# A change to a kernel

A Trainium2 kernel in Tile. Each change is traced through the code before it is run; then its result is given, and at the end why.

## The inputs

From the reference program:

~~~python
D_MODEL = 1024
BATCH = 1
SEQ = 512
DEPTH = 1
PLE_DIM = 256
D_POOL = 512
POOL_WINDOWS = (2, 4, 8, 16)
N_POOL_GROUPS = len(POOL_WINDOWS)
POOL_GROUP = D_POOL // N_POOL_GROUPS
D_ATTN = D_MODEL - D_POOL
N_HEADS = 8
HEAD_DIM = D_ATTN // N_HEADS
MOBA_BLOCK = 256
MOBA_TOPK = 3
Q_CHUNK = 32
NUM_BUCKETS = 32
MAX_DISTANCE = 128
D_FF = 2816
CONV_WIDTH = 3
EPS = 1e-6
D_IN = D_POOL + 3 * D_ATTN
kernel_name = "hybrid_pool_moba_convffn_block"
_drawn_inputs = setup_inputs
def setup_inputs(seed: int = 0) -> dict:
    key = jax.random.key(seed)
    ks = jax.random.split(key, 20)
    f32 = jnp.float32
    nrm = lambda k, shape, s: jax.random.normal(k, shape, f32) * s
    gain = lambda k: 1.0 + nrm(k, (DEPTH, D_MODEL), 0.05)
    return {
        "x": nrm(ks[0], (BATCH, SEQ, D_MODEL), 1.0),
        "p": nrm(ks[1], (DEPTH, BATCH, SEQ, PLE_DIM), 1.0),
        "rel_bias": nrm(ks[2], (NUM_BUCKETS, N_HEADS), 0.5),
        "g_mix_pre": gain(ks[3]),
        "g_mix_post": gain(ks[4]),
        "g_ffn_pre": gain(ks[5]),
        "g_ffn_post": gain(ks[6]),
        "w_in": nrm(ks[7], (DEPTH, D_MODEL, D_IN), D_MODEL ** -0.5),
        "w_pool": nrm(ks[8], (DEPTH, N_POOL_GROUPS, POOL_GROUP, POOL_GROUP), POOL_GROUP ** -0.5),
        "pool_scale": 1.0 + nrm(ks[9], (DEPTH, D_POOL), 0.1),
        "w_out": nrm(ks[10], (DEPTH, D_MODEL, D_MODEL), D_MODEL ** -0.5),
        "w_up": nrm(ks[11], (DEPTH, D_MODEL, 2 * D_FF), D_MODEL ** -0.5),
        "conv_w": nrm(ks[12], (DEPTH, CONV_WIDTH, D_FF), CONV_WIDTH ** -0.5),
        "conv_b": nrm(ks[13], (DEPTH, D_FF), 0.02),
        "w_down": nrm(ks[14], (DEPTH, D_FF, D_MODEL), D_FF ** -0.5),
        "w_ple": nrm(ks[15], (DEPTH, PLE_DIM, D_MODEL), PLE_DIM ** -0.5),
        "w_ple_gate": nrm(ks[16], (DEPTH, D_MODEL, D_MODEL), D_MODEL ** -0.5),
    }
def setup_inputs(seed=0):
    import zlib
    import numpy as np
    out = dict(_drawn_inputs(seed))
    spreads = {}
    factors = {'conv_b': 5.198}
    for name, (base, spread) in spreads.items():
        noise = np.random.default_rng([zlib.crc32(name.encode()), seed]).standard_normal(out[name].shape)
        drawn = base * np.exp(spread * noise) if base else spread * noise
        out[name] = __import__('jax').numpy.asarray(drawn.astype(out[name].dtype))
    for name, factor in factors.items():
        out[name] = (out[name] * factor).astype(out[name].dtype)
    return out
~~~

## The kernel

This version passes the check below.

~~~python
import math
from contextlib import ExitStack
import numpy as np
import concourse.bass as bass
import concourse.tile as tile
from concourse import mybir
from concourse._compat import with_exitstack
from concourse.masks import make_identity
F32 = mybir.dt.float32
F32R = mybir.dt.float32r
AF = mybir.ActivationFunctionType
ALU = mybir.AluOpType
PSUM = bass.MemoryType.PSUM
DRAM = bass.MemoryType.DRAM
P = 128
S = 512
D = 1024
NT = S // P
KD = D // P
PLE = 256
H = 8
DH = 64
FF = 2816
NF = FF // P
EPS = 1e-6
VW = 640
MASKED = 3.0e38
GELU_C = math.sqrt(2.0 / math.pi)
GELU_A = 0.044715
class _Weights:
    RAW, PAIRS = 2, 6
    def __init__(self, nc, pool):
        self.nc, self.pool = nc, pool
        self.chunks, self.raw, self.pairs = [], {}, {}
        self.loaded = self.split = self.used = 0
    def cols(self, w, col):
        self.chunks.append((w[:, col:col + 256].rearrange("(k p) c -> p k c", p=P), 2))
    def rows(self, w, k0, n, col, width):
        src = w[k0 * P:(k0 + n) * P, col:col + width]
        self.chunks.append((src.rearrange("(k p) c -> p k c", p=P), 1))
    def load(self, between=None):
        c = self.loaded
        src, _ = self.chunks[c]
        raw = self.pool.tile([P, 2048], F32, tag="raw", name=f"raw{c}", bufs=self.RAW)
        self.raw[c] = raw.rearrange("p (a b) -> p a b", a=src.shape[1])
        n = 2 if c < 2 else 1
        step = src.shape[1] // n
        for i in range(n):
            part = slice(i * step, (i + 1) * step)
            self.nc.sync.dma_start(self.raw[c][:, part, :], src[:, part, :])
            if between is not None:
                between(i)
        self.loaded += 1
    def ahead(self, n):
        while self.split < min(self.used + n, 2 * len(self.chunks)):
            c, s = divmod(self.split, 2)
            while self.loaded <= c:
                self.load()
            raw, axis = self.raw[c], self.chunks[c][1]
            half = raw.shape[axis] // 2
            part = slice(s * half, (s + 1) * half)
            view = raw[:, part, :] if axis == 1 else raw[:, :, part]
            pair = []
            for kind in "hl":
                t = self.pool.tile([P, 1024], F32R, tag="w" + kind, name=f"w{kind}{self.split}", bufs=self.PAIRS)
                pair.append(t.rearrange("p (a b) -> p a b", a=view.shape[1]))
            self.nc.scalar.copy(pair[0], view)
            self.nc.vector.tensor_sub(pair[1], view, pair[0].bitcast(F32))
            self.pairs[self.split] = pair
            self.split += 1
            if s == 1:
                del self.raw[c]
                while self.loaded < min(c + 1 + self.RAW, len(self.chunks)):
                    self.load()
    def take(self):
        self.ahead(1)
        self.used += 1
        return self.pairs.pop(self.used - 1)
@with_exitstack
def hybrid_layer(ctx, tc, x, p, rel_bias, g_mix_pre, g_mix_post, g_ffn_pre, g_ffn_post, w_in, w_pool,
                 pool_scale, w_out, w_up, conv_w, conv_b, w_down, w_ple, w_ple_gate, onehot, out):
    nc = tc.nc
    act, dve, pool, pe, sp = nc.scalar, nc.vector, nc.gpsimd, nc.tensor, nc.sync
    const = ctx.enter_context(tc.tile_pool(name="const", bufs=1))
    small = ctx.enter_context(tc.tile_pool(name="small", bufs=6))
    keep = ctx.enter_context(tc.tile_pool(name="keep", bufs=1))
    wts = ctx.enter_context(tc.tile_pool(name="wts", bufs=1))
    psum = ctx.enter_context(tc.tile_pool(name="psum", bufs=1, space=PSUM))
    dram = ctx.enter_context(tc.tile_pool(name="dram", bufs=1, space=DRAM))
    banks = {"mm": 2, "s": 3, "pt": 3}
    def bank(name, tag="mm"):
        return psum.tile([P, 512], F32, tag=tag, name=name, bufs=banks[tag])
    W = _Weights(nc, wts)
    for k0 in (0, 4):
        W.rows(w_in, k0, 4, 1536, 512)
    W.cols(w_in, 512)
    W.cols(w_in, 1024)
    W.cols(w_in, 0)
    W.cols(w_in, 768)
    W.cols(w_in, 1280)
    W.cols(w_in, 256)
    for n in range(2):
        for k0 in (0, 4):
            W.rows(w_out, k0, 4, 512 * n, 512)
    for fb in range(NF // 2):
        W.cols(w_up, 256 * fb)
        W.cols(w_up, FF + 256 * fb)
        if fb == 0:
            W.rows(w_ple, 0, 2, 0, D)
    for _ in range(2):
        for fb in range(NF // 2):
            W.rows(w_down, 2 * fb, 2, 0, D)
    for n in range(2):
        for k0 in (0, 4):
            W.rows(w_ple_gate, k0, 4, 512 * n, 512)
    def mm3(o, st, mv, first, last):
        pe.matmul(o, st[1], mv[0], start=first, stop=False)
        pe.matmul(o, st[0], mv[1], start=False, stop=False)
        pe.matmul(o, st[0], mv[0], start=False, stop=last)
    def split(pair, src):
        act.copy(pair[0], src)
        dve.tensor_sub(pair[1], src, pair[0].bitcast(F32))
    ident = const.tile([P, P], F32, name="ident")
    make_identity(nc, ident)
    mhalf = const.tile([P, 1], F32, name="mhalf")
    pool.memset(mhalf, -0.5)
    def gains(pl, g, name):
        t = pl.tile([P, D], F32, name=name)
        sp.dma_start(t, bass.AP(tensor=g.tensor, offset=g.offset, ap=[[0, P], [1, D]]))
        return t
    def mean_square(src, junk, name):
        ms = small.tile([P, 1], F32, tag="ms", name=name)
        act.activation(junk, src, AF.Square, scale=D ** -0.5, accum_out=ms)
        return ms
    def rstd_of(ms, name, add=EPS):
        r = small.tile([P, 1], F32, tag="rstd", name=name)
        pool.tensor_scalar(r, ms, add, None, op0=ALU.add)
        pool.tensor_tensor(out=r, in0=r, in1=mhalf, op=ALU.pow)
        return r
    hT = [keep.tile([P, NT, KD, P], F32R, name=f"hT{i}") for i in range(2)]
    def put_transposed(t, src, tag):
        for c in range(2):
            ps = bank(f"tr{t}_{c}", tag)
            for k in range(4):
                pe.transpose(ps[:, k * P:(k + 1) * P], src[:, (4 * c + k) * P:(4 * c + k + 1) * P], ident)
            split([q[:, t, 4 * c:4 * c + 4] for q in hT], ps.rearrange("p (k q) -> p k q", k=4))
    def h_moving(k, half=None):
        part = slice(0, NT) if half is None else slice(2 * half, 2 * half + 2)
        return [q[:, part, k, :] for q in hT]
    def h_stationary(t, k):
        return [q[:, t, k, :] for q in hT]
    def token_product(o, t, subs, ks, first, last, st):
        for k in ks:
            mm3(o, st(t, k), [q[:, k % 2, :] for q in subs[k // 2]], first and k == ks[0], last and k == ks[-1])
    ph1 = ExitStack()
    yt_pool = ph1.enter_context(tc.tile_pool(name="yt", bufs=1, side="right"))
    yT = [yt_pool.tile([P, KD, S], F32R, name=f"yT{i}") for i in range(2)]
    at = ExitStack()
    ap_ = at.enter_context(tc.tile_pool(name="attn", bufs=1, reuse_waits="tile"))
    V = ap_.tile([P, NT, H // 2, 2, 2, DH], F32R, name="V")
    T = ap_.tile([P, H, S], F32, name="T")
    early_ctx = ExitStack()
    early = early_ctx.enter_context(tc.tile_pool(name="early", bufs=1))
    ones = early.tile([1, P], F32, name="ones")
    pool.memset(ones, 1.0)
    g_row = early.tile([1, D], F32, name="g_row")
    xs = [early.tile([P, D], F32, name=f"xa{t}") for t in range(NT)]
    def load_x(t):
        sp.dma_start(xs[t], x[t * P:(t + 1) * P, :])
    sp.dma_start(g_row, bass.AP(tensor=g_mix_pre.tensor, offset=g_mix_pre.offset, ap=[[0, 1], [1, D]]))
    load_x(0)
    W.load(lambda i: load_x(1) if i == 1 else None)
    W.load(lambda i: load_x(2) if i == 1 else None)
    load_x(3)
    oh = early.tile([32, VW], F32, name="oh")
    sp.dma_start(oh, onehot)
    rb = early.tile([32, H], F32, name="rb")
    sp.dma_start(rb, rel_bias)
    g_ps = [bank(f"g_pre{c}", "s") for c in range(2)]
    for c in range(2):
        pe.matmul(g_ps[c], ones, g_row[:, c * 512:(c + 1) * 512], start=True, stop=True)
    hn = {}
    def first_norm(t):
        hn[t] = early.tile([P, D], F32, tag="hn", name=f"hn{t}", bufs=2)
        r = rstd_of(mean_square(xs[t], hn[t], f"msx{t}"), f"rx{t}")
        for c in range(2):
            part = slice(c * 512, (c + 1) * 512)
            dve.scalar_tensor_tensor(hn[t][:, part], xs[t][:, part], r, g_ps[c], op0=ALU.mult, op1=ALU.mult)
    vps = {}
    def keep_values(t):
        v = vps[t].rearrange("p (g e d) -> p g e d", e=2, d=DH)
        for e in range(2):
            split((V[:, t, :, e, e, :], V[:, t, :, e, 1 - e, :]), v[:, :, e, :])
    def value_part(t, ks, first, last):
        if first:
            vps[t] = bank(f"v{t}")
        token_product(vps[t], t, vsub, ks, first, last, h_stationary)
    vsub = []
    first_norm(0)
    W.ahead(1)
    put_transposed(0, hn[0], "pt")
    W.ahead(2)
    first_norm(1)
    vsub += [W.take() for _ in range(2)]
    value_part(0, range(4), True, False)
    vsub += [W.take() for _ in range(2)]
    put_transposed(1, hn[1], "pt")
    value_part(0, range(4, KD), False, True)
    first_norm(2)
    keep_values(0)
    put_transposed(2, hn[2], "pt")
    value_part(1, range(KD), True, True)
    first_norm(3)
    put_transposed(3, hn[3], "pt")
    W.ahead(2)
    keep_values(1)
    value_part(2, range(KD), True, True)
    keep_values(2)
    value_part(3, range(KD), True, True)
    keep_values(3)
    vb = early.tile([H, VW], F32, name="vb")
    for c in range(2):
        ps = bank(f"vb{c}", "s")
        pe.matmul(ps[:H, :VW // 2], rb, oh[:, c * VW // 2:(c + 1) * VW // 2], start=True, stop=True)
        act.mul(vb[:, c * VW // 2:(c + 1) * VW // 2], ps[:H, :VW // 2], -1.0)
    dve.memset(vb[:, S:], MASKED)
    scr = dram.tile([H, P, VW], F32, name="scr")
    sp.dma_start(scr, vb[:, None, :].to_broadcast([H, P, VW]))
    sp.dma_start(T, bass.AP(tensor=scr.tensor, offset=scr.offset + 127, ap=[[VW - 1, P], [P * VW, H], [1, S]]))
    early_ctx.close()
    ap2 = at.enter_context(tc.tile_pool(name="attn2", bufs=1, reuse_waits="tile"))
    wpool = ap2.tile([P, S], F32, tag="d", name="wpool", bufs=1).rearrange("p (g d) -> p g d", g=4)
    sp.dma_start(wpool, w_pool.rearrange("g c d -> c g d"))
    wp = [ap2.tile([P, 4, P], F32R, name=f"wp{i}") for i in range(2)]
    pscale = ap2.tile([P, 4], F32, name="pscale")
    with nc.allow_non_contiguous_dma(reason="512 values"):
        sp.dma_start(pscale, pool_scale.rearrange("(g p) -> p g", p=P))
    inv_count = ap2.tile([P, 16], F32, name="inv_count")
    pool.iota(inv_count, pattern=[[1, 16]], base=1, channel_multiplier=0, allow_small_or_imprecise_dtypes=True)
    dve.reciprocal(inv_count, inv_count)
    ub = [ap2.tile([P, 16 + S], F32, name=f"u{i}") for i in range(3)]
    for u in ub:
        pool.memset(u[:, :16], 0.0)
    def project(name, tag="mm"):
        w = W.take()
        ps = bank(name, tag)
        for k in range(KD):
            mm3(ps, [q[:, k, :] for q in w], h_moving(k), k == 0, k == KD - 1)
        W.ahead(3)
        return ps
    qT, kT, L = {}, {}, {}
    def query(hp):
        ps = project(f"q{hp}")
        qT[hp] = ap2.tile([P, S], F32, tag="qT", name=f"qT{hp}", bufs=2)
        act.mul(qT[hp], ps, -(DH ** -0.5))
    def key(hp):
        ps = project(f"k{hp}")
        kT[hp] = ap2.tile([P, S], F32, tag="kT", name=f"kT{hp}", bufs=2)
        act.copy(kT[hp], ps)
    place = {3: (0, 0, 768), 2: (1, 0, 384), 0: (1, 384, 0), 1: (2, 0, 128)}
    def scores(h):
        hp, e = divmod(h, 2)
        rows = slice(e * DH, (e + 1) * DH)
        bk = [bank(f"s{h}_{b}", "s") for b in range(3)]
        for i, (b, c, _) in place.items():
            n = (i + 1) * P
            pe.matmul(bk[b][:, c:c + n], qT[hp][rows, i * P:n], kT[hp][rows, :n], start=True, stop=True)
        L[h] = ap2.tile([P, 1280], F32, tag="L", name=f"L{h}", bufs=1)
        m = small.tile([P, 12], F32, tag="m", name=f"m{h}", bufs=2)
        for i, (b, c, o) in place.items():
            n = (i + 1) * P
            l = L[h][:, o:o + n]
            dve.tensor_tensor_reduce(out=l, in0=bk[b][:, c:c + n], in1=T[:, h, S - n:], scale=1.0, scalar=MASKED,
                                     op0=ALU.add, op1=ALU.min, accum_out=m[:, i:i + 1])
            act.activation(l, l, AF.Exp, bias=m[:, i:i + 1], scale=-1.0, accum_out=m[:, 4 + i:5 + i])
        dve.reciprocal(m[:, 8:], m[:, 4:8])
        for i, (b, c, o) in place.items():
            l = L[h][:, o:o + (i + 1) * P]
            dve.tensor_scalar_mul(l, l, m[:, 8 + i:9 + i])
    PT = [ap2.tile([P, 1408], F32R, name=f"PT{i}") for i in range(2)]
    pool.memset(ub[0], 0.0)
    for q in PT:
        act.copy(q[:, :P], ub[0][:, :P])
    groups = (((0, 0), (0, 1), (0, 2), (0, 3)), ((1, 1), (1, 2), (1, 3)), ((2, 2), (2, 3), (3, 3)))
    def transposes(h):
        at_ = P
        for b, blocks in enumerate(groups):
            ps = bank(f"pt{h}_{b}", "pt")
            for c, (j, i) in enumerate(blocks):
                o = place[i][2] + j * P
                pe.transpose(ps[:, c * P:(c + 1) * P], L[h][:, o:o + P], ident)
            n = len(blocks) * P
            split([q[:, at_:at_ + n] for q in PT], ps[:, :n])
            at_ += n
    def moving(q, j):
        if j < 3:
            o = (P, P + 512, P + 896)[j]
            return q[:, o:o + (NT - j) * P]
        return q.rearrange("p (a b) -> p a b", b=P)[:, 0::10, :]
    def values(h):
        hp, e = divmod(h, 2)
        ps = bank(f"o{h}", "pt")
        for j in range(NT):
            o = ps[:, min(j, 2) * P:]
            if j == 3:
                o = o.rearrange("p (a b) -> p a b", b=P)
            w = V[:, j, hp, e].rearrange("p a d -> p (a d)")
            for c in (1, 0):
                pe.matmul(o, w, moving(PT[c], j), start=j == 0 and c == 1, stop=j == NT - 1 and c == 0)
        rows = slice(e * DH, (e + 1) * DH)
        other = slice((1 - e) * DH, (2 - e) * DH)
        hi, lo = (q[rows, 4 + hp, :] for q in yT)
        t = ap2.tile([P, S], F32, tag="t", name=f"t{h}", bufs=1)
        act.copy(t[rows, :], ps[other, :])
        act.copy(hi, ps[rows, :])
        d = ap2.tile([P, S], F32, tag="d", name=f"d{h}", bufs=1)
        dve.tensor_sub(d[rows, :], ps[rows, :], hi.bitcast(F32))
        dve.tensor_add(lo, d[rows, :], t[rows, :])
    pooled = {}
    def pool_in(g):
        w = 2 << g
        ps = project(f"u{g}")
        act.copy(ub[0][:, 16:], ps)
        src = ub[0]
        for lvl in range(g + 1):
            nxt = ub[1 + lvl % 2]
            pool.tensor_tensor(out=nxt[:, 16:], in0=src[:, 16:], in1=src[:, 16 - (1 << lvl):16 + S - (1 << lvl)],
                               op=ALU.add)
            src = nxt
        pool.tensor_tensor(out=src[:, 16:16 + w], in0=src[:, 16:16 + w], in1=inv_count[:, :w], op=ALU.mult)
        pool.tensor_scalar(src[:, 16 + w:], src[:, 16 + w:], 1.0 / w, None, op0=ALU.mult)
        pooled[g] = ap2.tile([P, S], F32, tag="pd", name=f"pd{g}", bufs=2)
        pool.tensor_tensor(out=pooled[g], in0=src[:, 16:], in1=ub[0][:, 16:], op=ALU.subtract)
    def pool_mid(g):
        src = pooled[g]
        pooled[g] = [ap2.tile([P, S], F32R, tag=f"p{i}", name=f"p{i}_{g}", bufs=1) for i in range(2)]
        split(pooled[g], src)
    def pool_out(g, tag="mm"):
        mp = bank(f"mix{g}", tag)
        mm3(mp, [q[:, g, :] for q in wp], pooled[g], True, True)
        act.mul(yT[0][:, g, :], mp, pscale[:, g:g + 1])
        dve.scalar_tensor_tensor(yT[1][:, g, :], mp, pscale[:, g:g + 1], yT[0][:, g, :].bitcast(F32),
                                 op0=ALU.mult, op1=ALU.subtract)
    def y_stationary(t, k):
        return [q[:, k, t * P:(t + 1) * P] for q in yT]
    yb = {}
    part = (4, 5, 0, 1, 6)
    query(0)
    query(1)
    key(0)
    key(1)
    split(wp, wpool)
    scores(0)
    fills = {0: [lambda: pool_in(0)], 1: [lambda: pool_in(1)],
             2: [lambda: query(2), lambda: pool_out(0)],
             3: [lambda: query(3), lambda: key(2), lambda: pool_out(1)],
             4: [lambda: key(3)], 5: [lambda: pool_in(2)],
             6: [lambda: pool_in(3)]}
    after = {1: lambda: pool_mid(0), 2: lambda: pool_mid(1), 6: lambda: pool_mid(2)}
    for h in range(H - 1):
        for f in fills[h]:
            f()
        transposes(h)
        scores(h + 1)
        values(h)
        if h in after:
            after[h]()
    wo = []
    def out_part(t, n, ks, first, last):
        if first:
            yb[t, n] = bank(f"y{t}_{n}", "mm" if t < 2 else "s")
        token_product(yb[t, n], t, wo, ks, first, last, y_stationary)
    wo = [W.take() for _ in range(4)]
    out_part(0, 0, part, True, False)
    transposes(H - 1)
    pool_out(2, "pt")
    out_part(1, 0, part, True, False)
    values(H - 1)
    pool_mid(3)
    out_part(2, 0, part, True, False)
    pool_out(3, "pt")
    out_part(3, 0, part, True, False)
    at.close()
    res = ctx.enter_context(tc.tile_pool(name="res", bufs=1, reuse_waits="tile"))
    X = [res.tile([P, D], F32, name=f"x{t}") for t in range(NT)]
    E = res.tile([P, NT, D], F32, name="ple")
    op_ = ph1.enter_context(tc.tile_pool(name="outp", bufs=1, side="right", reuse_waits="tile"))
    g_post = gains(op_, g_mix_post, "g_mix_post")
    g_pre = gains(op_, g_ffn_pre, "g_ffn_pre")
    for t in range(NT):
        sp.dma_start(X[t], x[t * P:(t + 1) * P, :])
    pin = res.tile([P, NT, PLE], F32, name="pin")
    sp.dma_start(pin, p.rearrange("(t q) c -> q t c", q=P))
    cw = res.tile([P, 4, NF], F32, name="cw")
    with nc.allow_non_contiguous_dma(reason="11k values, once"):
        sp.dma_start(cw[:, :3, :], conv_w.rearrange("w (f p) -> p w f", p=P))
        sp.dma_start(cw[:, 3, :], conv_b.rearrange("(f p) -> p f", p=P))
    ya = [op_.tile([P, D], F32, tag="ya", name=f"ya{t}", bufs=4) for t in range(NT)]
    s0 = []
    for t in range(NT):
        out_part(t, 0, (2, 3, 7), False, True)
        if t == NT - 1:
            wo = [W.take() for _ in range(4)]
            W.ahead(1)
        junk = op_.tile([P, D], F32, tag="hn", name=f"junk{t}", bufs=2)
        ms = mean_square(yb[t, 0], junk[:, :512], f"msy{t}_0")
        s = op_.tile([P, 1], F32, tag="s0", name=f"s0_{t}", bufs=NT)
        pool.tensor_scalar(s, ms, EPS, None, op0=ALU.add)
        s0.append(s)
        dve.tensor_mul(ya[t][:, :512], yb[t, 0], g_post[:, :512])
        if t < NT - 1:
            W.ahead(2)
    def second_norm(t, n=0):
        hn = op_.tile([P, D], F32, tag="hn", name=f"h2n{t}", bufs=2)
        ms = mean_square(yb[t, 1], hn[:, :512], f"msy{t}_1")
        dve.tensor_mul(ya[t][:, 512:], yb[t, 1], g_post[:, 512:])
        r = rstd_of(ms, f"ry{t}", s0[t])
        dve.scalar_tensor_tensor(X[t], ya[t], r, X[t], op0=ALU.mult, op1=ALU.add)
        ms = mean_square(X[t], hn, f"msh{t}")
        dve.tensor_mul(ya[t], X[t], g_pre)
        r = rstd_of(ms, f"rh{t}")
        W.ahead(n)
        dve.tensor_scalar_mul(hn, ya[t], r)
        return hn
    hn = [None] * NT
    low, high = range(4), range(4, KD)
    out_part(0, 1, range(KD), True, True)
    W.ahead(2)
    hn[0] = second_norm(0)
    out_part(1, 1, range(KD), True, True)
    hn[1] = second_norm(1)
    out_part(2, 1, low, True, False)
    put_transposed(0, hn[0], "pt")
    out_part(2, 1, high, False, True)
    hn[2] = second_norm(2)
    out_part(3, 1, low, True, False)
    put_transposed(1, hn[1], "pt")
    out_part(3, 1, high, False, True)
    W.ahead(3)
    hn[3] = second_norm(3, 4)
    c_ = {}
    def gate_post(f, pg):
        c0 = cp.tile([P, S], F32, tag="c0", name=f"c0_{f}")
        act.activation(c0, pg, AF.Identity, bias=cw[:, 3, f:f + 1], scale=cw[:, 2, f:f + 1])
        dve.scalar_tensor_tensor(c0[:, 1:], pg[:, :S - 1], cw[:, 1, f:f + 1], c0[:, 1:], op0=ALU.mult, op1=ALU.add)
        dve.scalar_tensor_tensor(c0[:, 2:], pg[:, :S - 2], cw[:, 0, f:f + 1], c0[:, 2:], op0=ALU.mult, op1=ALU.add)
        sq = cp.tile([P, S], F32, tag="sq", name=f"sq_{f}")
        act.square(sq, c0)
        dve.tensor_scalar(sq, sq, GELU_A * GELU_C, GELU_C, op0=ALU.mult, op1=ALU.add)
        dve.tensor_mul(sq, sq, c0)
        act.activation(sq, sq, AF.Tanh)
        dve.scalar_tensor_tensor(c0, sq, 1.0, c0, op0=ALU.add, op1=ALU.mult)
        c_[f] = c0
    def value_post(f, pv):
        dve.scalar_tensor_tensor(M[:, f, :], c_.pop(f), 0.5, pv, op0=ALU.mult, op1=ALU.mult)
    first = []
    def up_half(i, half):
        w, ps = first[i]
        for k in range(KD):
            mm3(ps[:, half * 256:(half + 1) * 256], [q[:, k, :] for q in w], h_moving(k, half), k == 0, k == KD - 1)
    for i in range(4):
        first.append((W.take(), bank(f"up{i}", "mm" if i < 2 else "s")))
        if i == 1:
            put_transposed(2, hn[2], "pt")
        if i == 3:
            put_transposed(3, hn[3], "pt")
            W.ahead(2)
        up_half(i, 0)
    ph1.close()
    late = ExitStack()
    lp = late.enter_context(tc.tile_pool(name="late", bufs=1, reuse_waits="tile"))
    M = lp.tile([P, NF, S], F32, name="M")
    dn_ctx = ExitStack()
    dp = dn_ctx.enter_context(tc.tile_pool(name="down", bufs=2, side="right", reuse_waits="tile"))
    g_post = gains(dp, g_ffn_post, "g_ffn_post")
    m_ = {}
    def m_split(i):
        if i < 2 * NF and i not in m_:
            pair, f = divmod(i, NF)
            m_[i] = [dp.tile([P, 2 * P], F32R, tag=f"m{c}", name=f"m{c}_{i}", bufs=3) for c in "hl"]
            split(m_[i], M[:, f, 2 * pair * P:2 * (pair + 1) * P])
    cp_ctx = ExitStack()
    cp = cp_ctx.enter_context(tc.tile_pool(name="conv", bufs=2, side="right", reuse_waits="tile"))
    for i, (post, f) in enumerate(((gate_post, 0), (gate_post, 1), (value_post, 0), (value_post, 1))):
        up_half(i, 1)
        W.ahead(min(3 + i, 5))
        post(f, first[i][1])
    pT = [cp.tile([P, 2, S], F32R, name=f"pT{i}", bufs=1) for i in range(2)]
    we = [W.take() for _ in range(2)]
    for k in range(2):
        ps = bank(f"trp{k}", "pt")
        for t in range(NT):
            pe.transpose(ps[:, t * P:(t + 1) * P], pin[:, t, k * P:(k + 1) * P], ident)
        split([q[:, k, :] for q in pT], ps)
    def embedding(t, n):
        ps = bank(f"e{t}_{n}", "pt")
        for k in range(2):
            mm3(ps, [q[:, k, t * P:(t + 1) * P] for q in pT], [q[:, 0, n * 512:(n + 1) * 512] for q in we[k]],
                k == 0, k == 1)
        act.copy(E[:, t, n * 512:(n + 1) * 512], ps)
    tags = ("mm", "s", "mm", "s", "s")
    u = 0
    for fb in range(1, NF // 2):
        for post in (gate_post, value_post):
            for f in (2 * fb, 2 * fb + 1):
                post(f, project(f"{post.__name__[:4]}{f}", tags[u % 5]))
                if f == NF - 1 and post is gate_post:
                    for c in range(3):
                        m_split(c)
                if u < 4:
                    embedding(u, 0)
                    embedding(u, 1)
                u += 1
    cp_ctx.close()
    zp = dn_ctx.enter_context(tc.tile_pool(name="down2", bufs=2, side="right", reuse_waits="tile"))
    def third_norm(t, acc):
        z = zp.tile([P, D], F32, tag="z", name=f"z{t}")
        ms = [mean_square(acc[n], z[:, n * 512:(n + 1) * 512], f"msd{t}_{n}") for n in range(2)]
        yield
        s = small.tile([P, 1], F32, tag="s1", name=f"s1_{t}")
        pool.tensor_scalar(s, ms[0], EPS, None, op0=ALU.add)
        r = rstd_of(ms[1], f"rd{t}", s)
        for n in range(2):
            dve.tensor_mul(z[:, n * 512:(n + 1) * 512], acc[n], g_post[:, n * 512:(n + 1) * 512])
            yield
        dve.scalar_tensor_tensor(X[t], z, r, X[t], op0=ALU.mult, op1=ALU.add)
        yield
        put_transposed(t, X[t], "mm" if t < 2 else "s")
        yield
    def steps(gens):
        for g in gens:
            yield from g
    todo = iter(())
    for pair in range(2):
        t0 = 2 * pair
        tg = ("mm", "mm", "s", "s") if pair == 0 else ("s", "pt", "pt", "pt")
        acc = [[bank(f"d{t0 + a}_{n}", tg[2 * a + n]) for n in range(2)] for a in range(2)]
        for f in range(NF):
            i = pair * NF + f
            for c in range(3):
                m_split(i + c)
            w = W.take()
            m = m_.pop(i)
            m_[i] = None
            for a in range(2):
                for n in range(2):
                    mm3(acc[a][n], [q[:, a * P:(a + 1) * P] for q in m], [q[:, 0, n * 512:(n + 1) * 512] for q in w],
                        f == 0, f == NF - 1)
            W.ahead(4)
            next(todo, None)
        todo = steps([third_norm(t0 + a, acc[a]) for a in range(2)])
    gp = dn_ctx.enter_context(tc.tile_pool(name="gatep", bufs=3, side="right", reuse_waits="tile"))
    def gate_out(t, c0, width, ps):
        cols = slice(c0, c0 + width)
        sg = gp.tile([P, width], F32, tag="sg", name=f"sg{t}_{c0}")
        act.activation(sg, ps, AF.Sigmoid)
        dve.tensor_mul(sg, sg, E[:, t, cols])
        dve.tensor_add(sg, sg, X[t][:, cols])
        sp.dma_start(out[t * P:(t + 1) * P, cols], sg)
    for _ in range(4):
        next(todo)
    wq = [W.take() for _ in range(4)]
    for n in range(2):
        for t in range(NT):
            ps = bank(f"g{t}_{n}")
            if n and t == NT - 1:
                for c in range(0, 512, 256):
                    sub = [[q[:, :, c:c + 256] for q in w] for w in wq]
                    token_product(ps[:, c:c + 256], t, sub, range(KD), True, True, h_stationary)
                    gate_out(t, n * 512 + c, 256, ps[:, c:c + 256])
                continue
            token_product(ps, t, wq, range(KD), True, True, h_stationary)
            if n == 0 and t < 2:
                next(todo)
                if t == 0:
                    for _ in range(4):
                        next(todo)
            if n == 0 and t == NT - 1:
                wq = [W.take() for _ in range(4)]
            elif n == 0 and t:
                W.ahead(2)
            gate_out(t, n * 512, 512, ps)
    dn_ctx.close()
    late.close()
def _bias_onehot():
    n = np.arange(S - 1, -1, -1)
    nf = np.maximum(n, 1).astype(np.float32)
    large = 16 + (np.log(nf / np.float32(16)) / np.float32(math.log(8.0)) * np.float32(16)).astype(np.int32)
    bucket = np.where(n < 16, n, np.minimum(large, 31))
    oh = np.zeros((32, VW), np.float32)
    oh[bucket, np.arange(S)] = 1.0
    return oh
_INS = ["x", "p", "rel_bias", "g_mix_pre", "g_mix_post", "g_ffn_pre", "g_ffn_post", "w_in", "w_pool",
        "pool_scale", "w_out", "w_up", "conv_w", "conv_b", "w_down", "w_ple", "w_ple_gate"]
_LEAD = {"x": 1, "p": 2, "rel_bias": 0}
def kernel(**inputs):
    import concourse.bacc as bacc
    from concourse.bass_utils import run_bass_kernel_spmd
    nc = bacc.Bacc("TRN2", target_bir_lowering=False, num_devices=1)
    arrays, args = {}, []
    def add(name, a):
        arrays[f"in_{name}"] = a
        args.append(nc.dram_tensor(f"in_{name}", a.shape, mybir.dt.from_np(a.dtype), kind="ExternalInput").ap())
    for name in _INS:
        a = np.ascontiguousarray(inputs[name])
        add(name, a.reshape(a.shape[_LEAD.get(name, 1):]))
    add("onehot", _bias_onehot())
    out = nc.dram_tensor("out", (S, D), F32, kind="ExternalOutput").ap()
    with tile.TileContext(nc) as tc:
        with tc.manual_schedule():
            hybrid_layer(tc, *args, out)
    r = run_bass_kernel_spmd(nc, [arrays], core_ids=[0])
    return r.results[0]["out"].reshape(1, S, D)
~~~

## The check

Each version is built for the chip and then run in the instruction-level simulator with its race detector on. The run must end, and the outputs must be finite and agree with the reference within bounds. A version can fail by a data race, a semaphore race, a deadlock, NaN or inf, wrong values, a read of memory that it has not written, or a refusal by the build. The simulator fills memory that was never written with NaN and refuses most reads of bytes that still belong to an earlier tile. Tile gives a tile its slot at its first write; tiles of one tag take their slots in the order in which the code first writes them, while other ready work may be reordered; a deadlock over slots is found when the kernel is built.

## Change 1, to the kernel above

~~~diff
--- before.py
+++ after.py
@@ -122,11 +122,14 @@
         dve.tensor_sub(pair[1], src, pair[0].bitcast(F32))
     ident = const.tile([P, P], F32, name="ident")
     make_identity(nc, ident)
+    cols = const.tile([P, 4 * NF + 4], F32, name="cols")
+    cw = cols[:, :4 * NF].rearrange("p (w f) -> p w f", w=4)
+    pscale = cols[:, 4 * NF:]
     mhalf = const.tile([P, 1], F32, name="mhalf")
     pool.memset(mhalf, -0.5)
     def gains(pl, g, name):
         t = pl.tile([P, D], F32, name=name)
-        sp.dma_start(t, bass.AP(tensor=g.tensor, offset=g.offset, ap=[[0, P], [1, D]]))
+        pool.dma_start(t, bass.AP(tensor=g.tensor, offset=g.offset, ap=[[0, P], [1, D]]))
         return t
     def mean_square(src, junk, name):
         ms = small.tile([P, 1], F32, tag="ms", name=name)
@@ -173,9 +176,14 @@
     W.load(lambda i: load_x(2) if i == 1 else None)
     load_x(3)
     oh = early.tile([32, VW], F32, name="oh")
-    sp.dma_start(oh, onehot)
+    act.dma_start(oh, onehot)
     rb = early.tile([32, H], F32, name="rb")
-    sp.dma_start(rb, rel_bias)
+    act.dma_start(rb, rel_bias)
+    rows = early.tile([4 * NF + 4, P], F32, name="rows")
+    act.dma_start(rows[:3 * NF], conv_w.rearrange("w (f p) -> (w f) p", p=P))
+    act.dma_start(rows[3 * NF:4 * NF], conv_b.rearrange("(f p) -> f p", p=P))
+    act.dma_start(rows[4 * NF:], pool_scale.rearrange("(g p) -> g p", p=P))
+    W.load()
     g_ps = [bank(f"g_pre{c}", "s") for c in range(2)]
     for c in range(2):
         pe.matmul(g_ps[c], ones, g_row[:, c * 512:(c + 1) * 512], start=True, stop=True)
@@ -199,54 +207,55 @@
     first_norm(0)
     W.ahead(1)
     put_transposed(0, hn[0], "pt")
+    vb = early.tile([H, VW], F32, name="vb")
+    vb_ps = [bank("vb0", "s"), bank("vb1", "pt")]
+    for c in range(2):
+        pe.matmul(vb_ps[c][:H, :VW // 2], rb, oh[:, c * VW // 2:(c + 1) * VW // 2], start=True, stop=True)
     W.ahead(2)
     first_norm(1)
     vsub += [W.take() for _ in range(2)]
     value_part(0, range(4), True, False)
     vsub += [W.take() for _ in range(2)]
     put_transposed(1, hn[1], "pt")
+    for c in range(2):
+        act.mul(vb[:, c * VW // 2:(c + 1) * VW // 2], vb_ps[c][:H, :VW // 2], -1.0)
+    pool.memset(vb[:, S:], MASKED)
     value_part(0, range(4, KD), False, True)
     first_norm(2)
     keep_values(0)
     put_transposed(2, hn[2], "pt")
     value_part(1, range(KD), True, True)
+    scr = dram.tile([H, P, VW], F32, name="scr")
+    sp.dma_start(scr, vb[:, None, :].to_broadcast([H, P, VW]))
+    sp.dma_start(T, bass.AP(tensor=scr.tensor, offset=scr.offset + 127, ap=[[VW - 1, P], [P * VW, H], [1, S]]))
     first_norm(3)
     put_transposed(3, hn[3], "pt")
+    ps = bank("rows", "pt")
+    pe.transpose(ps[:, :4 * NF + 4], rows, ident[:4 * NF + 4, :4 * NF + 4])
+    act.copy(cols, ps[:, :4 * NF + 4])
     W.ahead(2)
     keep_values(1)
     value_part(2, range(KD), True, True)
     keep_values(2)
     value_part(3, range(KD), True, True)
     keep_values(3)
-    vb = early.tile([H, VW], F32, name="vb")
-    for c in range(2):
-        ps = bank(f"vb{c}", "s")
-        pe.matmul(ps[:H, :VW // 2], rb, oh[:, c * VW // 2:(c + 1) * VW // 2], start=True, stop=True)
-        act.mul(vb[:, c * VW // 2:(c + 1) * VW // 2], ps[:H, :VW // 2], -1.0)
-    dve.memset(vb[:, S:], MASKED)
-    scr = dram.tile([H, P, VW], F32, name="scr")
-    sp.dma_start(scr, vb[:, None, :].to_broadcast([H, P, VW]))
-    sp.dma_start(T, bass.AP(tensor=scr.tensor, offset=scr.offset + 127, ap=[[VW - 1, P], [P * VW, H], [1, S]]))
     early_ctx.close()
     ap2 = at.enter_context(tc.tile_pool(name="attn2", bufs=1, reuse_waits="tile"))
     wpool = ap2.tile([P, S], F32, tag="d", name="wpool", bufs=1).rearrange("p (g d) -> p g d", g=4)
     sp.dma_start(wpool, w_pool.rearrange("g c d -> c g d"))
     wp = [ap2.tile([P, 4, P], F32R, name=f"wp{i}") for i in range(2)]
-    pscale = ap2.tile([P, 4], F32, name="pscale")
-    with nc.allow_non_contiguous_dma(reason="512 values"):
-        sp.dma_start(pscale, pool_scale.rearrange("(g p) -> p g", p=P))
     inv_count = ap2.tile([P, 16], F32, name="inv_count")
     pool.iota(inv_count, pattern=[[1, 16]], base=1, channel_multiplier=0, allow_small_or_imprecise_dtypes=True)
     dve.reciprocal(inv_count, inv_count)
     ub = [ap2.tile([P, 16 + S], F32, name=f"u{i}") for i in range(3)]
     for u in ub:
         pool.memset(u[:, :16], 0.0)
-    def project(name, tag="mm"):
+    def project(name, tag="mm", n=3):
         w = W.take()
         ps = bank(name, tag)
         for k in range(KD):
             mm3(ps, [q[:, k, :] for q in w], h_moving(k), k == 0, k == KD - 1)
-        W.ahead(3)
+        W.ahead(n)
         return ps
     qT, kT, L = {}, {}, {}
     def query(hp):
@@ -319,7 +328,7 @@
     pooled = {}
     def pool_in(g):
         w = 2 << g
-        ps = project(f"u{g}")
+        ps = project(f"u{g}", n=4 if g == 3 else 3)
         act.copy(ub[0][:, 16:], ps)
         src = ub[0]
         for lvl in range(g + 1):
@@ -388,13 +397,10 @@
     g_post = gains(op_, g_mix_post, "g_mix_post")
     g_pre = gains(op_, g_ffn_pre, "g_ffn_pre")
     for t in range(NT):
-        sp.dma_start(X[t], x[t * P:(t + 1) * P, :])
-    pin = res.tile([P, NT, PLE], F32, name="pin")
-    sp.dma_start(pin, p.rearrange("(t q) c -> q t c", q=P))
-    cw = res.tile([P, 4, NF], F32, name="cw")
-    with nc.allow_non_contiguous_dma(reason="11k values, once"):
-        sp.dma_start(cw[:, :3, :], conv_w.rearrange("w (f p) -> p w f", p=P))
-        sp.dma_start(cw[:, 3, :], conv_b.rearrange("(f p) -> p f", p=P))
+        pool.dma_start(X[t], x[t * P:(t + 1) * P, :])
+    pT = [res.tile([P, 2, S], F32R, name=f"pT{i}") for i in range(2)]
+    pin = op_.tile([P, NT, PLE], F32, name="pin")
+    pool.dma_start(pin, p.rearrange("(t q) c -> q t c", q=P))
     ya = [op_.tile([P, D], F32, tag="ya", name=f"ya{t}", bufs=4) for t in range(NT)]
     s0 = []
     for t in range(NT):
@@ -425,6 +431,11 @@
     hn = [None] * NT
     low, high = range(4), range(4, KD)
     out_part(0, 1, range(KD), True, True)
+    for k in range(2):
+        ps = bank(f"trp{k}", "pt")
+        for t in range(NT):
+            pe.transpose(ps[:, t * P:(t + 1) * P], pin[:, t, k * P:(k + 1) * P], ident)
+        split([q[:, k, :] for q in pT], ps)
     W.ahead(2)
     hn[0] = second_norm(0)
     out_part(1, 1, range(KD), True, True)
@@ -440,17 +451,20 @@
     hn[3] = second_norm(3, 4)
     c_ = {}
     def gate_post(f, pg):
-        c0 = cp.tile([P, S], F32, tag="c0", name=f"c0_{f}")
+        c0 = cp.tile([P, S], F32, tag="c0", name=f"c0_{f}", bufs=3)
         act.activation(c0, pg, AF.Identity, bias=cw[:, 3, f:f + 1], scale=cw[:, 2, f:f + 1])
         dve.scalar_tensor_tensor(c0[:, 1:], pg[:, :S - 1], cw[:, 1, f:f + 1], c0[:, 1:], op0=ALU.mult, op1=ALU.add)
         dve.scalar_tensor_tensor(c0[:, 2:], pg[:, :S - 2], cw[:, 0, f:f + 1], c0[:, 2:], op0=ALU.mult, op1=ALU.add)
+        c_[f] = c0
+        return lambda: gelu(f)
+    def gelu(f):
+        c0 = c_[f]
         sq = cp.tile([P, S], F32, tag="sq", name=f"sq_{f}")
         act.square(sq, c0)
         dve.tensor_scalar(sq, sq, GELU_A * GELU_C, GELU_C, op0=ALU.mult, op1=ALU.add)
         dve.tensor_mul(sq, sq, c0)
         act.activation(sq, sq, AF.Tanh)
         dve.scalar_tensor_tensor(c0, sq, 1.0, c0, op0=ALU.add, op1=ALU.mult)
-        c_[f] = c0
     def value_post(f, pv):
         dve.scalar_tensor_tensor(M[:, f, :], c_.pop(f), 0.5, pv, op0=ALU.mult, op1=ALU.mult)
     first = []
@@ -481,17 +495,14 @@
             split(m_[i], M[:, f, 2 * pair * P:2 * (pair + 1) * P])
     cp_ctx = ExitStack()
     cp = cp_ctx.enter_context(tc.tile_pool(name="conv", bufs=2, side="right", reuse_waits="tile"))
+    rest = lambda: None
     for i, (post, f) in enumerate(((gate_post, 0), (gate_post, 1), (value_post, 0), (value_post, 1))):
         up_half(i, 1)
         W.ahead(min(3 + i, 5))
-        post(f, first[i][1])
-    pT = [cp.tile([P, 2, S], F32R, name=f"pT{i}", bufs=1) for i in range(2)]
+        more = post(f, first[i][1])
+        rest()
+        rest = more or (lambda: None)
     we = [W.take() for _ in range(2)]
-    for k in range(2):
-        ps = bank(f"trp{k}", "pt")
-        for t in range(NT):
-            pe.transpose(ps[:, t * P:(t + 1) * P], pin[:, t, k * P:(k + 1) * P], ident)
-        split([q[:, k, :] for q in pT], ps)
     def embedding(t, n):
         ps = bank(f"e{t}_{n}", "pt")
         for k in range(2):
@@ -503,7 +514,9 @@
     for fb in range(1, NF // 2):
         for post in (gate_post, value_post):
             for f in (2 * fb, 2 * fb + 1):
-                post(f, project(f"{post.__name__[:4]}{f}", tags[u % 5]))
+                ps = project(f"{post.__name__[:4]}{f}", tags[u % 5])
+                rest()
+                rest = post(f, ps) or (lambda: None)
                 if f == NF - 1 and post is gate_post:
                     for c in range(3):
                         m_split(c)
@@ -549,6 +562,7 @@
             W.ahead(4)
             next(todo, None)
         todo = steps([third_norm(t0 + a, acc[a]) for a in range(2)])
+    late.close()
     gp = dn_ctx.enter_context(tc.tile_pool(name="gatep", bufs=3, side="right", reuse_waits="tile"))
     def gate_out(t, c0, width, ps):
         cols = slice(c0, c0 + width)
@@ -581,7 +595,6 @@
                 W.ahead(2)
             gate_out(t, n * 512, 512, ps)
     dn_ctx.close()
-    late.close()
 def _bias_onehot():
     n = np.arange(S - 1, -1, -1)
     nf = np.maximum(n, 1).astype(np.float32)
~~~

### Trace

1. Hunks in order.
- a. New `cols` [128, 92] in `const`; `cw` and `pscale` become views of it; `gains` issues from `pool`.
- b. `oh`, `rb` load from `act`; new `rows` [92, 128] in `early`, three DMAs; one extra `W.load()` (tag "raw", `RAW` = 2).
- c. `vb` matmuls move up, banks `vb0` ("s") and `vb1` ("pt"); `act.mul`, the memset (now `pool`), `scr` and `T` DMAs move up; new bank `rows` ("pt"), transpose, copy to `cols`.
- d. `pscale` DMA removed; `project` takes `n`.
- e. `pool_in(3)` runs `W.ahead(4)` (tags "wh", "wl", 6 slots each).
- f. `X`, `pin` load from `pool`; `pT` to `res`, `pin` to `op_`; `cw` DMAs removed.
- g. `trp` transposes ("pt") move behind `out_part(0, 1, ...)`.
- h. `gate_post` split, `gelu` deferred; "c0" gets 3 slots.
- i. Both loops call `rest()`.
- j. `late.close()` moves ahead of `gatep`.

2. The extra load, counters. Before it `loaded` = 2 (`raw0`, `raw1`). `W.load()` makes `raw2`, `loaded` = 3. `W.ahead(1)` splits pair 0; `W.ahead(2)` splits pair 1 with s = 1, and `loaded < min(0 + 1 + 2, ...)` is 3 < 3, false. Pair 3 then loads chunk 3 as before. Each chunk is loaded once and in order.

3. The extra load, slots. Does `raw2` wait on something that waits on it? It is the third "raw" tile for two slots, first written by `self.nc.sync.dma_start`. It needs `raw0` released, which needs the readers for pairs 0 and 1: `self.nc.scalar.copy(pair[0], view)` and `self.nc.vector.tensor_sub(...)`. These are written later in the program than the load, on other engines. In program order ahead of them on `act`: the five DMA issues, the Square of `xs[0]`, the `put_transposed(0)` copies. On `dve`: `first_norm(0)` and the subtractions. Those need `g_row`, `xs[0]`, `raw0`, all issued on `sp` before `raw2`, plus `ident`, `ones`, `mhalf`. Since `oh` and `rb` left `sp`, the `vb` matmuls do not sit behind `raw2`. Behind it on `sp` come `raw3`, `scr`, `T`, none needed by pairs 0 and 1. No cycle exists among the instructions; `sp` stalls until pair 1 is done. How `tc.manual_schedule()` places a first write that precedes the release in program order is not printed.

4. Bank tag "s", 3 slots. `g_pre0`, `g_pre1` stay live until `first_norm(3)`. `vb0` is the third and last "s" tile before `scores(0)`; `act.mul` frees it. Three tiles, three slots.

5. Bank tag "pt", 3 slots, in write order: `tr0_0`, `tr0_1`, `vb1`, `tr1_0`, `tr1_1`, `tr2_0`. `tr1_0` and `tr1_1` need the two `tr0` tiles, freed by their `split` calls. `tr2_0` comes after `act.mul` has read `vb1` in program order. `rows` follows `tr3_1` and needs only an earlier split to finish. `trp0`, `trp1` find `mix3` and the older "pt" tiles read before `at.close()`. Meanwhile `y0_1` holds "mm". No tile waits on a later reader.

6. `vb` and `T`. `act.mul` covers columns 0:320 and 320:640; `pool.memset(vb[:, S:], MASKED)` follows and overwrites 512:640. That is a write after write on one tile across ScalarE and GpSimd, tracked on `vb` and written in the right order. `vb` is SBUF, so GpSimd may write it; the Trainium skill, PSUM — Partial Sum Buffer, bars it only from PSUM. `scr` reads `vb` after all three writes, and `T` reads the tile `scr` after that.

7. Layout of `cols`. `rows` partitions 0:66 hold `conv_w` as index w·22 + f, 66:88 hold `conv_b` at 66 + f, 88:92 hold `pool_scale` group g. All 92 are written, each row 128 contiguous floats. The transpose gives `ps[p, r]` = `rows[r, p]`, shape [128, 92], with `ident[:92, :92]` starting at partition 0 like `rows`. `cw[:, 3, f]` is column 66 + f = `conv_b[f·128 + p]`; `cw[:, 2, 21]` is column 65 = `conv_w[2, 21·128 + p]`; `pscale[:, 3]` is column 91. The copy reads exactly the 92 written columns. It precedes `pool_out(0)`, the first reader. The later local `cols = slice(...)` lives inside `gate_out`, and the slices named `rows` are local to `scores` and `values`.

8. Pair slots in `pool_in(3)`. Takes so far: 4 for values and 12 projections, so `used` = 16 after `u3` takes pair 15. `W.ahead(4)` splits up to pair 19. Pair 19 needs pair 13's slot, read by `key(3)` at h = 4. Pair 19 has s = 1, c = 9, so chunks up to 11 load; `raw11` needs `raw9`, whose readers were just written. `wo` then takes 16 to 19 with nothing left to split. The ring holds.

9. `pin` and `pT`. `pin` is last read by the `trp` transposes, well before `ph1.close()`. `pT` sits in `res`, open to the end, and is written before `embedding`. The `pool` DMAs are fp32 to fp32 and number eight; the step-0 source of `gains` is a repeated source, which the Trainium skill, DMA: Bandwidth & Descriptors, allows.

10. First FFN loop. i=0: conv 0, `rest` = gelu 0. i=1: conv 1, gelu(0). i=2: `value_post(0)` pops `c_[0]`, already through gelu; then gelu(1). i=3: `value_post(1)`; `rest` is empty because `value_post` returns None. Order correct.

11. Main loop, fb=1: gate 2 (empty rest, conv 2); gate 3 (gelu(2), conv 3); value 2 (gelu(3), pop 2); value 3 (empty, pop 3). `gelu(3)` reads `c_[3]` before its pop. fb=5 and fb=10 repeat this; the loop ends on value 21 with nothing pending. At most two "c0" tiles are live. The `m_split(0..2)` at f = 21 read `M[:, 0..2]`, long written.

12. Space per partition, in bytes. `wts` 2·8192 + 12·4096 = 65536; `hT` 32768; `const` and `small` about 2 KiB: base near 100400.
- Early: `yT` 32768, `V` 16384, `T` 16384, `early` about 35000 with `rows` 512. About 201000; growth under 1 KiB.
- Output phase: `res` 16384 + 16384 + up to 8192 for `pT` = 40960; `yT` 32768; `outp` 4096 + 4096 + 4096 + 16384 + 8192 = 36864 plus `s0`. Sum near 211200 against about 208 KiB, the usable size in the Trainium skill, SBUF — State Buffer. It fits by about 1.6 KiB on this count, even with every unnamed tag separate.
- FFN phase: 100400 + 40960 + `M` 45056 + `down` (8192 + 6144) + `conv` (6144 + 4096) = 210992, also under.

13. `late.close()`. `M` is last read by `m_split(43)` inside the pair loop; `third_norm` and `gate_out` never touch it. `late` is the newest left-side pool, so closing order on that side holds, and the right-side pools close afterwards.

14. Weighing. No race, stale read or wrong index was found. Risks remain, among them the early `raw2` write, which could be reported as a slot deadlock at build, and the thin space margin in the output phase. The first is the riskiest; it is closed by `act.dma_start(oh, onehot)` and `act.dma_start(rb, rel_bias)`, which leave nothing behind `raw2` on `sp` that the readers of `raw0` need. The forecast is a pass.

Verdict before the run: it passes the check (chance of passing: 62 in 100).

### Result

The version passed the check.

## Why change 1 passed

A near version deadlocked:

~~~text
DeadlockException: Deadlock detected!
Tile v0_172 (needed by I-173, InstMatmult from kernel.py::117) is waiting for a slot of tag 'mm' of pool 'psum' (bufs=2); all of that tag's slots are held by vb0_156, vb1_157.
If the tiles on a line above must be live at the same time, raise bufs= for their tag or give some of them another tag.
  line 622, in kernel: with tile.TileContext(nc) as tc:
~~~

From that version to this one:

~~~diff
--- before.py
+++ after.py
@@ -209,5 +209,5 @@
     put_transposed(0, hn[0], "pt")
     vb = early.tile([H, VW], F32, name="vb")
-    vb_ps = [bank(f"vb{c}") for c in range(2)]
+    vb_ps = [bank("vb0", "s"), bank("vb1", "pt")]
     for c in range(2):
         pe.matmul(vb_ps[c][:H, :VW // 2], rb, oh[:, c * VW // 2:(c + 1) * VW // 2], start=True, stop=True)
~~~

The change moves the two `vb` matmuls ahead of `value_part(0, range(4), True, False)` but leaves their only readers, the two `act.mul` calls, after `put_transposed(1, hn[1], "pt")`. Both banks are therefore held when `v0` is first written.

The rule comes from the code and the message: the tiles of a tag that are live together must fit `banks = {"mm": 2, "s": 3, "pt": 3}`. The line `vb_ps = [bank("vb0", "s"), bank("vb1", "pt")]` respects it. `vb0` takes the third "s" slot beside `g_pre0` and `g_pre1`. `vb1` takes one "pt" slot and leaves two for `tr1_0` and `tr1_1`. Both "mm" slots stay free for `v0`.

The near version's `bank(f"vb{c}")` defaults to "mm". Its message shows `v0_172` waiting while `vb0_156` and `vb1_157` hold both slots. The rest of the cycle is not named. Likely `act.mul` queues behind the `act.copy` of the `tr1` splits, whose transposes queue behind I-173 on TensorE. The kernel is traced inside `tc.manual_schedule()`, under which each engine issues its instructions in the order written. Tile finds such a deadlock while building, so no program results.

In the original kernel each `act.mul` directly followed its matmul, after `first_norm(3)` had finished with `g_pre`. The passing version was not run on a chip.

The trace in hindsight. The forecast was right. Steps 4 and 5 decided it: three "s" tiles for three slots, two "pt" slots left for `tr1`.

Step 3 is false in "Since `oh` and `rb` left `sp`, the `vb` matmuls do not sit behind `raw2`": both loads are written before the added `W.load()`, so on `sp` they would precede `raw2` too. Step 14's "closed by `act.dma_start(oh, onehot)`" repeats this; the closing fact is that pairs 0 and 1 need nothing issued after `raw2` on `sp`. Step 14 also ranked `raw2` above the `vb` tags.

Step 3 rested on the unprinted `tc.manual_schedule()`, step 12 on an estimated base. The pass settles both doubts: the early `raw2` write builds, and SBUF fits.

To carry over. When a PSUM write is moved earlier than its reader, list every tile of the same tag, the default tag included, that is still live at the write or first written between the two, and count those live together against `bufs`. If the tag is full, none of its other slots can come free first, and the reader depends on work queued behind the waiting tile's first write, the build deadlocks.
